# A change to a kernel

A Trainium2 kernel in raw Bass. Each change is traced through the code before it is run; then its result is given, and at the end why.

## The inputs

From the reference program:

~~~python
D_MODEL = 1024
BATCH = 1
SEQ = 256
DEPTH = 2
N_MIXERS = 2
SB_HEADS = 16
SB_HEAD_DIM = D_MODEL // SB_HEADS
Q_BLOCK = 128
RET_HEADS = 8
RET_QK_DIM = D_MODEL // RET_HEADS
RET_V_DIM = 2 * RET_QK_DIM
RET_CHUNK = 128
ROPE_BASE = 10000.0
N_EXPERTS = 16
N_GROUPS = 4
EXPERTS_PER_GROUP = N_EXPERTS // N_GROUPS
TOP_K = 2
D_EXPERT = D_MODEL // 2
N_SB = (DEPTH + 1) // 2
N_RET = DEPTH // 2
DEEPNORM_ALPHA = (2 * DEPTH) ** 0.25
DEEPNORM_BETA = (8 * DEPTH) ** -0.25
LN_EPS = 1e-5
DEPTH_2 = 1
SSM_WIDTH = D_MODEL // 2
SSM_GROUP = 16
SSM_GROUPS = SSM_WIDTH // SSM_GROUP
SSM_STATE = 64
DT_MIN = 1e-3
DT_MAX = 1e-1
ATTN_HEADS = 8
ATTN_KV_HEADS = 2
HEAD_DIM = 64
ATTN_WIDTH = ATTN_HEADS * HEAD_DIM
IDX_HEADS = 8
IDX_DIM = 32
TOPK_MAX = 256
ROPE_THETA = 10000.0
NEG_BIG = -1e30
PEER_HEADS = 8
PEER_KEYS = 128
PEER_EXPERTS = PEER_KEYS * PEER_KEYS
PEER_KEY_DIM = 128
PEER_TOPK = 16
PEER_CHUNK = 128
NORM_EPS = 1e-6
IN_WIDTH = sum(IN_SPLITS)
_drawn_inputs = setup_inputs
def setup_inputs(seed=0):
    out = dict(first_inputs(seed))
    for name, value in second_inputs(seed + 1).items():
        if name != "x":
            out[name + "_2"] = value
    return out
def setup_inputs(seed=0):
    import zlib
    import numpy as np
    out = dict(_drawn_inputs(seed))
    spreads = {}
    factors = {'ret_gn_g': 2.8,
     'a_re_2': 200.0,
     'norm_f_g_2': 22.945,
     'a_im_2': 30.376,
     'log_dt_2': 30.824,
     'b_re_2': 37.92,
     'b_im_2': 37.152,
     'c_re_2': 35.232,
     'c_im_2': 38.168}
    for name, (base, spread) in spreads.items():
        noise = np.random.default_rng([zlib.crc32(name.encode()), seed]).standard_normal(out[name].shape)
        drawn = base * np.exp(spread * noise) if base else spread * noise
        out[name] = __import__('jax').numpy.asarray(drawn.astype(out[name].dtype))
    for name, factor in factors.items():
        out[name] = (out[name] * factor).astype(out[name].dtype)
    return out
~~~

## The kernel

This version passes the check below. Parts that the changes do not touch are left out, as marked.

~~~python
from contextlib import ExitStack
import concourse.bass as bass
import numpy as np
from concourse import mybir
from concourse.alu_op_type import AluOpType as ALU
F32 = mybir.dt.float32
BF16 = mybir.dt.bfloat16
I32 = mybir.dt.int32
F32R = mybir.dt.float32r
U32 = mybir.dt.uint32
ACT = mybir.ActivationFunctionType
AX = mybir.AxisListType
P = 128
T = 256
TT = T // P
D = 1024
# ... lines 17 to 44 left out
MODS = 3 * KD
SPLIT_K = 2 * KD
# ... lines 47 to 53 left out
class Core:
    def __init__(self, nc, ctx, inputs):
# ... lines 56 to 59 left out
        self.bank = ctx.enter_context(nc.psum_tensor("bank", [P, 8, 512], F32))
        self.consts = self.sb("consts", [P, 7, P])
        self.ident = self.consts[:, 0, :]
        self.tri_neg = self.consts[:, 1, :]
        self.ones_neg = self.consts[:, 2, :]
        self.swap128 = self.consts[:, 3, :]
        self.swap64 = self.consts[:, 4, :]
        self.swap32 = self.consts[:, 5, :]
        self.iota = self.consts[:, 6, :]
# ... lines 69 to 103 left out
    K.fetched = max(K.fetched, upto)
def wait_chunk(pe, K, n):
    pe.wait_ge(K.landed[n % RING], 16 * (n // RING + 1))
def feature_product(pe, K, n, xT, bank0, slot=None, land=None):
# ... lines 108 to 116 left out
def token_product(pe, K, n, xT, banks, cols=COLS, kt=KD, start=True, stop=True):
    wait_chunk(pe, K, n)
    w = K.ring[:, n % RING, 0:kt * cols].rearrange("p (k c) -> p k c", k=kt)
    for tt in range(TT):
# ... lines 121 to 126 left out
    def __init__(self, K, scope, name, n0, x=None, x_done=False):
        split = lambda n, shape: scope.enter_context(K.nc.sbuf_tensor(f"{name}_{n}", [P] + shape, F32R))
        self.K, self.n0 = K, n0
# ... lines 130 to 180 left out
        for tt in range(TT):
# ... lines 182 to 207 left out
    K.hT = sb("hT", [P, KD, T])
    K.mod = sb("mod", [P, 3 * D])
    K.ring = sb("ring", [P, RING, CHUNK])
    K.c_row = sb("c_row", [P, D])
    K.mods, K.mod_bias = sb("mods", [P, 4, MODS]), sb("mod_bias", [P, 4, MODS])
    K.ln_cols, K.cols = sb("ln_cols", [P, 2, 4, KD]), sb("cols", [P, 2, KD])
    K.router, K.router_b = sb("router", [P, KD, EXPERTS]), sb("router_b", [P, EXPERTS])
def split_buffers(K, scope):
    K.halves = scope.enter_context(K.nc.sbuf_tensor("halves", [P, 2, KD * T], F32R))
    K.x_hi, K.x_lo = (K.halves[:, i, :].rearrange("p (k t) -> p k t", k=KD) for i in range(2))
class Modulations:
    def __init__(self, K, scope, name, blocks, slots):
        self.K, self.blocks, self.slots = K, blocks, slots
        self.ring = scope.enter_context(K.nc.sbuf_tensor(f"{name}_mod_ring", [P, slots, D], F32))
        self.junk = K.mod[:, D:2 * D].bitcast(BF16).rearrange("p (b k) -> p b k", b=2)
        self.landed = [K.sem(f"{name}_mod_in{i}") for i in range(slots)]
        self.used = K.sem(f"{name}_mod_used")
    def fetch(self, sp, first, last):
        for b in range(first, last):
            if b >= self.slots:
                sp.wait_ge(self.used, b - self.slots + 1)
            row, p = self.blocks[b]
            sp.dma_start(self.ring[:, b % self.slots, :], self.K.A["ada_t"][row, p]).then_inc(self.landed[b % self.slots], 16)
    def fold(self, dve, first, last):
        c_wide = self.K.bank[:, 6:8, :].rearrange("p b c -> p (b c)")
        for b in range(first, last):
            row, p = self.blocks[b]
            dve.wait_ge(self.landed[b % self.slots], 16 * (b // self.slots + 1))
            if b >= 2:
                dve.wait_ge(self.used, b - 1)
            dve.tensor_tensor_reduce(out=self.junk[:, b % 2, :], in0=self.ring[:, b % self.slots, :], in1=c_wide, scale=1.0, scalar=0.0,
                                     op0=ALU.mult, op1=ALU.add, accum_out=self.K.mods[:, row, p:p + 1]).then_inc(self.used, 1)
def norm_columns(dve, c, K, norm, row):
    c.do(dve.tensor_tensor(K.mods[:, row, 0:SPLIT_K], K.mods[:, row, 0:SPLIT_K], K.mod_bias[:, row, 0:SPLIT_K], ALU.add))
    shift, scale = (K.mods[:, row, i:SPLIT_K:2] for i in range(2))
    c.step(dve.tensor_tensor(K.cols[:, 0, :], K.ln_cols[:, 0, norm, :], scale, ALU.mult))
    c.do(dve.tensor_tensor(K.cols[:, 1, :], K.ln_cols[:, 1, norm, :], scale, ALU.mult))
    c.do(dve.tensor_tensor(K.cols[:, 1, :], K.cols[:, 1, :], shift, ALU.add))
class GateRow:
    def __init__(self, K, name, row, banks):
        self.K, self.row, self.banks = K, row, banks
        self.column, self.diagonal, self.made, self.taken = (
            K.sem(f"{name}_gate_{s}") for s in ("column", "diagonal", "made", "taken"))
        self.diag = K.mod[:, 0:D].rearrange("p (k f) -> p k f", k=KD)
    def vector(self, dve):
        gate = self.K.mods[:, self.row, SPLIT_K:MODS]
        dve.tensor_tensor(gate, gate, self.K.mod_bias[:, self.row, SPLIT_K:MODS], ALU.add).then_inc(self.column, 1)
    def scalar_diagonal(self, act, ks=range(KD)):
        act.wait_ge(self.column, 1)
        for k in ks:
            gate = self.K.mods[:, self.row, SPLIT_K + k:SPLIT_K + k + 1]
            act.activation(self.diag[:, k, :], self.K.ident, ACT.Copy, scale=gate).then_inc(self.diagonal, 1)
    def tensor(self, pe):
        pe.wait_ge(self.diagonal, KD)
        for i in range(2):
            pe.matmul(self.K.bank[:, self.banks + i, :], self.K.ones_neg, self.diag[:, 4 * i:4 * i + 4, :], start=True,
                      stop=True).then_inc(self.made, 1)
    def scalar_take(self, act):
        for i in range(2):
# ... lines 267 to 272 stand in the diff
        for k in range(KD):
            out = K.bank[:, (6 + k // 2) % 8, (k % 2) * T + tt * P:(k % 2) * T + (tt + 1) * P]
            last = pe.transpose(out, h[:, tt, k * P:(k + 1) * P], K.ident)
    last.then_inc(turned, 1)
def evacuate_turned(act, K, turned, evac):
    act.wait_ge(turned, 1)
    for b in range(4):
        act.activation(K.hT[:, 2 * b:2 * b + 2, :], K.bank[:, (6 + b) % 8, :].rearrange("p (k t) -> p k t", k=2),
                       ACT.Copy).then_inc(evac, 1)
def router_logits(pe, K, norm, tt):
    pe.wait_ge(norm.h_first, tt + 1)
    pe.wait_ge(norm.h_second, tt + 1)
    for k in range(KD):
        pe.matmul(K.bank[:, 0, tt * EXPERTS:(tt + 1) * EXPERTS], K.hT[:, k, tt * P:(tt + 1) * P], K.router[:, k, :],
                  start=(k == 0), stop=(k == KD - 1))
class LayerNorm:
    def __init__(self, K, scope, name, s, split=False, last=False, by_half=False):
        self.K, self.s, self.split, self.last, self.by_half = K, s, split, last, by_half
        sb = lambda n, shape: scope.enter_context(K.nc.sbuf_tensor(f"{name}_norm_{n}", shape, F32))
        self.stats, self.mv, self.std = sb("stats", [P, TT, 2, 6]), sb("mv", [P, TT, 2]), sb("std", [P, TT])
        self.eps = sb("eps", [P, 1])
# ... lines 294 to 300 stand in the diff
                last = pe.transpose(self.K.bank[:, 4 + 2 * tt + half, k % 4 * P:(k % 4 + 1) * P],
                                    self.K.x[:, tt, k * P:(k + 1) * P], self.K.ident)
            last.then_inc(self.turned, 1)
    def scalar_std(self, act, tt):
        act.wait_ge(self.var_ready, tt + 1)
        act.activation(self.std[:, tt:tt + 1], self.mv[:, tt, 1:2], ACT.Sqrt, bias=self.eps[:]).then_inc(self.std_ready, 1)
    def scalar_take(self, act, tt):
        K, mine = self.K, slice(tt * P, (tt + 1) * P)
        act.wait_ge(self.turned, 2 * tt + 1)
        for k in range(4):
            last = act.activation(K.hT[:, k, mine], K.bank[:, 4 + 2 * tt, k * P:(k + 1) * P], ACT.Identity,
                                  bias=K.cols[:, 1, k:k + 1], scale=K.cols[:, 0, k:k + 1])
        last.then_inc(self.h_first, 1)
        if self.split:
            act.wait_ge(self.y_made, 2 * TT)
            for half, ready in ((0, self.h_first), (1, self.h_second)):
                act.wait_ge(ready, tt + 1)
                ks = slice(4 * half, 4 * half + 4)
                act.activation(K.x_hi[:, ks, mine], K.hT[:, ks, mine], ACT.Copy).then_inc(self.x_high, 1)
    def start(self, dve):
        self.c = Chain(dve, self.chain)
        self.c.step(dve.memset(self.eps[:], LN_EPS))
    def vector_half(self, dve, n, tt, half):
        K, c, s, cols = self.K, self.c, self.s, slice(half * 512, (half + 1) * 512)
        dve.wait_ge(self.y_made, n + 1)
        c.do(dve.tensor_tensor(s[:, tt, cols], K.bank[:, 2 * (1 - half) + tt if self.by_half else 2 * tt + half, :], K.mod[:, 2 * D + half * 512:2 * D + (half + 1) * 512],
                               ALU.mult))
        c.do(dve.scalar_tensor_tensor(s[:, tt, cols], K.x[:, tt, cols], ALPHA, s[:, tt, cols], ALU.mult, ALU.add))
        c.do(dve.bn_stats(self.stats[:, tt, half, :], s[:, tt, cols]))
    def vector_var(self, dve, tt):
        dve.bn_aggr(self.mv[:, tt, :], self.stats[:, tt, :, :]).then_inc(self.var_ready, 1)
    def vector_norm(self, dve, tt):
        K, c, s = self.K, self.c, self.s
        dve.wait_ge(self.std_ready, tt + 1)
        c.do(dve.reciprocal(self.std[:, tt:tt + 1], self.std[:, tt:tt + 1]))
        for half in range(2):
            cols = slice(half * 512, (half + 1) * 512)
            dve.tensor_scalar(K.x[:, tt, cols], s[:, tt, cols], self.mv[:, tt, 0:1], self.std[:, tt:tt + 1], ALU.subtract,
                              ALU.mult).then_inc(self.x_ready, 1)
    def vector_take(self, dve, tt):
        K, c, mine = self.K, self.c, slice(tt * P, (tt + 1) * P)
        dve.wait_ge(self.turned, 2 * tt + 2)
        for k in range(4, KD):
            last = dve.tensor_scalar(K.hT[:, k, mine], K.bank[:, 5 + 2 * tt, (k - 4) * P:(k - 3) * P], K.cols[:, 0, k:k + 1],
                                     K.cols[:, 1, k:k + 1], ALU.mult, ALU.add)
        last.then_inc(self.h_second, 1)
        if self.split:
            for half in range(2):
                dve.wait_ge(self.x_high, 2 * tt + half + 1)
# ... lines 350 to 354 left out
def stick_breaking_stage(K):
# ... lines 356 to 359 left out
    with ExitStack() as stage:
# ... lines 361 to 372 left out
        with ExitStack() as scope, nc.Block() as block:
# ... lines 374 to 399 left out
            def _(pe):
                pe.wait_ge(K.loaded, 32)
                for k in range(KD):
                    for tt in range(TT):
                        out = K.bank[:, k // 2, (k % 2) * T + tt * P:(k % 2) * T + (tt + 1) * P]
                        pe.transpose(out, K.x[:, tt, k * P:(k + 1) * P], K.ident).then_inc(turned, 1)
# ... lines 406 to 454 left out
            def _(act):
                act.dma_start(K.consts[:], K.A["consts"]).then_inc(K.loaded, 16)
# ... lines 457 to 566 left out
                        act.activation(zabs[:, i % NB, :], zabs[:, i % NB, :], ACT.Exp, scale=-1.0).then_inc(soft, 1)
                        act.wait_ge(soft, 2 * i + 1)
                        act.activation(soft_b[:, i % NB, :], zabs[:, i % NB, :], ACT.Ln, bias=1.0).then_inc(soft, 1)
                    h = i - 1
                    if h >= 0:
                        act.wait_ge(s_made, h + 1)
                        if h >= NB:
                            act.wait_ge(o_made, h - NB + 1)
                        act.activation(a_b[:, h % NB, :], sbank(h), ACT.Exp).then_inc(a_made, 1)
            @block.gpsimd
            def _(pool):
                mask = dict(compare_op=ALU.is_gt, fill=0.0, base=0, pattern=[[0, 2], [1, P]], channel_multiplier=-1)
                for i in range(SB_HEADS + 1):
                    if i < SB_HEADS:
                        pool.wait_ge(sp_made, i + 1)
                        d = diagonal(sp_b[:, i % NB, :])
                        pool.affine_select(out=d, in_=d, **mask).then_inc(sp_masked, 1)
                    if i >= 1:
                        pool.wait_ge(a_made, i)
                        d = diagonal(a_b[:, (i - 1) % NB, :])
                        pool.affine_select(out=d, in_=d, **mask).then_inc(a_masked, 1)
        heads.close()
        n_out = START["sb_out"]
        with ExitStack() as scope, nc.Block() as block:
            s = scope.enter_context(nc.sbuf_tensor("sb_norm_s", [P, TT, D], F32))
            norm = LayerNorm(K, scope, "sb", s)
            gate = GateRow(K, "sb", 0, 4)
            chain = K.sem("sb_out_dve")
            @block.sync
            def _(sp):
                mods.fetch(sp, REST + mods.slots, len(FIRST_MODS))
                fetch_chunks(sp, K, next_start("sb_out") + RING)
            @block.tensor
            def _(pe):
                def product(tt, dh):
                    wait_chunk(pe, K, n_out + dh)
                    w = K.ring[:, (n_out + dh) % RING, :].rearrange("p (k c) -> p k c", k=KD)
                    for k in range(KD):
                        last = pe.matmul(K.bank[:, 2 * tt + dh, :], oT[:, k, tt * P:(tt + 1) * P], w[:, k, :],
                                         start=(k == 0), stop=(k == KD - 1))
                    last.then_inc(norm.y_made, 1)
                    if tt == TT - 1:
                        pe.wait_ge(norm.y_made, 2 * tt + dh + 1)
                        pe.sem_inc(K.chunk_used, 1)
                product(0, 0)
                gate.tensor(pe)
                product(0, 1)
                product(1, 0)
                norm.tensor_turn(pe, 0)
# ... lines 616 to 622 stand in the diff
                gate.scalar_diagonal(act)
                gate.scalar_take(act)
                for tt in range(TT):
                    norm.scalar_std(act, tt)
                    norm.scalar_take(act, tt)
            @block.vector
            def _(dve):
                c = Chain(dve, chain)
                dve.wait_ge(mods.used, REST)
                dve.wait_ge(K.small_loaded, 48)
                gate.vector(dve)
                norm_columns(dve, c, K, 0, 1)
                norm.start(dve)
                mods.fold(dve, REST, REST + 5)
                dve.wait_ge(gate.taken, 2)
                norm.vector_half(dve, 0, 0, 0)
                mods.fold(dve, REST + 5, REST + 8)
                norm.vector_half(dve, 1, 0, 1)
                norm.vector_var(dve, 0)
                norm.vector_norm(dve, 0)
                mods.fold(dve, REST + 8, len(FIRST_MODS))
                norm.vector_half(dve, 2, 1, 0)
                norm.vector_take(dve, 0)
                norm.vector_half(dve, 3, 1, 1)
                norm.vector_var(dve, 1)
                norm.vector_norm(dve, 1)
                norm.vector_take(dve, 1)
def moe_stage(K, layer):
    nc = K.nc
    name = f"moe{layer}"
    n0, n_end = START[name], next_start(name)
    s_ = lambda s: K.sem(f"{name}_{s}")
    exp_ready, exp_made, group_ready, ranks_made, weights_ready, flag_ready = (
        s_(s) for s in ("exp_ready", "exp_made", "group", "ranks", "weights", "flag"))
    silu_done, prod_done, hidden_done, chain, spread, copied = (
        s_(s) for s in ("silu", "prod", "hidden", "dve", "spread", "copied"))
    with ExitStack() as stage:
        sb = lambda n, s, dt=F32: stage.enter_context(nc.sbuf_tensor(f"{name}_{n}", s, dt))
        with ExitStack() as dense:
            w_room = dense.enter_context(nc.sbuf_tensor(f"{name}_w_room", [P, EXPERTS * T], F32))
        y_hi = sb("y_hi", [P, GROUPS, D], F32R)
        with ExitStack() as dense:
            room = dense.enter_context(nc.sbuf_tensor(f"{name}_room", [P, EXPERTS * T], F32))
        slots_lo = sb("slots_lo", [P, KD, GROUPS * P], F32R)
        slots_hi = sb("slots_hi", [P, KD, GROUPS * P], F32R)
        h_hi, h_lo = (K.halves[:, i, :].rearrange("p (t d) -> p t d", t=TT) for i in range(2))
        y_lo = K.halves[:].rearrange("p i c -> p (i c)").rearrange("p (g d) -> p g d", g=GROUPS)
        g_row, b_row = K.mod[:, D:2 * D], sb("b_row", [P, D])[:]
        norm = LayerNorm(K, stage, name, room[:, 2 * D:4 * D].rearrange("p (t d) -> p t d", t=TT), split=(layer == 0), last=(layer == 1))
        gate = GateRow(K, name, 2 * layer + 1, 2)
# ... lines 673 to 766 left out
        hi_done, lo_done, q_used, turned, hid_h, hid_l, taken = (
            s_(s) for s in ("hi", "lo", "q_used", "turned", "hid_h", "hid_l", "taken"))
# ... lines 769 to 775 left out
        def tensor_gathered(pe):
# ... lines 777 to 788 left out
            def spread_hot():
                pe.wait_ge(slots_l, KD)
                for g in range(GROUPS):
                    for tt in range(TT):
                        last = pe.transpose(K.bank[:, 4 + g // 2, (g % 2) * T + tt * P:(g % 2) * T + (tt + 1) * P],
                                            hot[:, tt, g, :].bitcast(F32), K.ident)
# ... lines 795 to 821 left out
            def turn_hidden(e):
                pe.wait_ge(hidden_done, e)
                for k in range(4):
                    last = pe.transpose(K.bank[:, 4, k * P:(k + 1) * P], hidden_s[:, k * P:(k + 1) * P], K.ident)
# ... lines 826 to 832 left out
                                             start=(first and r == 0 and q == 0),
                                             stop=(final and r == PER_GROUP - 1 and q == Q - 1))
                    return last
                pe.wait_ge(hid_l, e)
                quarters(c, product)
            def experts(i):
                for r in range(PER_GROUP):
                    e = number(i, r)
                    if r == 0 and i is not None:
                        down_product(chunk(i, -1, 2), PER_GROUP * i + (PER_GROUP - 1), 2)
                    if i is not None or r:
                        pe.wait_ge(silu_done, e)
                    up_product(i, r, 0)
                    if i is None and r == 0:
                        spread_hot()
                    if i is None and r == 1:
                        pe.wait_ge(copied, 1)
                        pe.wait_ge(slot_taken, 1)
                    if i is not None or r:
                        turn_hidden(e)
                    up_product(i, r, 1)
                    if i is None and r == 2:
                        gate.tensor(pe)
                    if r < PER_GROUP - 1 and (i is not None or r):
                        if r == 1 and i is not None:
                            pe.wait_ge(y_low, i + 1)
                        down_product(chunk(i, r, 2), e, (r - 1) % PER_GROUP)
            experts(None)
            for i in range(GROUPS - 1):
                experts(i)
            down_product((LAST_DOWN - 1, 0), EXPERTS - 1, PER_GROUP - 2)
            turn_hidden(EXPERTS)
            down_product((LAST_DOWN, 0), EXPERTS, PER_GROUP - 1)
            pe.wait_ge(gate.taken, 2)
            def scatter(tt, dh, groups):
                for g in groups:
                    for n, half in enumerate((y_hi, y_lo)):
                        last = pe.matmul(K.bank[:, 2 * tt + dh, :], hotT[:, g, tt * P:(tt + 1) * P],
                                         half[:, g, dh * 512:(dh + 1) * 512], start=(g == 0 and n == 0),
                                         stop=(g == GROUPS - 1 and n == 1))
                if g == GROUPS - 1:
                    last.then_inc(norm.y_made, 1)
            for dh in range(2):
                scatter(0, dh, range(GROUPS - 1))
            pe.wait_ge(y_low, GROUPS)
            for dh in range(2):
                scatter(0, dh, (GROUPS - 1,))
            for dh in range(2):
# ... lines 881 to 887 stand in the diff
                for q in range(Q):
                    if q == 0:
                        act.wait_ge(K.landed[at % RING], 16 * (at // RING + 1) if isinstance(c[1], int) else
                                    16 * (3 * PER_GROUP // RING) * c[2] + 16 * (at // RING + 1))
                    act.wait_ge(q_used, Q * c[1] + (Q * c[0] + q + 1))
                    act.activation(w_hi[:, q, :], K.ring[:, at % RING, q * CHUNK // Q:(q + 1) * CHUNK // Q],
                                   ACT.Copy).then_inc(hi_done, 1)
                    if after and q in after:
                        after[q]()
            def of(i, r, m):
                return chunk(i, r, m) + (i,)
            def hidden_high(e):
                act.wait_ge(turned, e)
                act.activation(hid_hi[:], K.bank[:, 4, :], ACT.Copy).then_inc(hid_h, 1)
            def silu_gate(i, r, e):
                c = chunk(i, r, 0)
                act.wait_ge(q_used, Q * c[1] + (Q * c[0] + 2 * Q))
                if i is not None or r:
                    act.wait_ge(hidden_done, e)
                act.activation(gated_s[:], K.bank[:, 0, :], ACT.Silu).then_inc(silu_done, 1)
            def take(g, done):
                act.wait_ge(q_used, done)
                out = y_hi[:, g, :] if isinstance(g, int) else y_hi[:, bass.ds(g, 1), :].rearrange("p o d -> p (o d)")
                act.activation(out, K.bank[:, 6:8, :].rearrange("p b c -> p (b c)"), ACT.Copy).then_inc(taken, 1)
            for k in range(KD):
                act.wait_ge(gathered, k + 1)
                act.activation(slots_hi[:, k, :], K.bank[:, 2 + k % 6, :], ACT.Copy).then_inc(slots_h, 1)
            def take_hot():
                act.wait_ge(made, 1)
                act.activation(hotT[:].rearrange("p g t -> p (g t)"), K.bank[:, 4:6, :].rearrange("p b c -> p (b c)"),
                               ACT.Copy).then_inc(copied, 1)
            def experts(i):
                for r in range(PER_GROUP):
                    e = number(i, r)
                    if r == 0 and i is not None:
                        high(of(i, -1, 2))
                    if r == 0 and i is None:
                        pass
                    elif r == 1 and i is not None:
                        high(of(i, r, 0), {1: lambda: take(i, Q * 3 * PER_GROUP * i + Q * (3 * PER_GROUP + 3))})
                    elif r == 2 and i is None:
                        high(of(i, r, 0), {q: lambda q=q: gate.scalar_diagonal(act, (2 * q, 2 * q + 1)) for q in range(Q)})
                    elif r == 3 and i is None:
                        high(of(i, r, 0), {0: lambda: gate.scalar_take(act)})
                    else:
                        high(of(i, r, 0))
                    after = {2: lambda: silu_gate(i, r, e)}
                    if i is not None or r:
# ... lines 936 to 947 left out
        def vector_gathered(dve, c_):
# ... lines 949 to 966 left out
            def take_low(g):
                dve.wait_ge(taken, g + 1)
# ... lines 969 to 1017 left out
        def tensor_dense(pe):
# ... lines 1019 to 1028 left out
            gate.tensor(pe)
            pe.wait_ge(gate.taken, 2)
            pe.wait_ge(weights_ready, 1)
            for tt in range(TT):
                last = pe.transpose(K.bank[:, 1, tt * P:(tt + 1) * P], comb[:, tt, :], K.ident)
# ... lines 1034 to 1067 left out
        def scalar_dense(act):
# ... lines 1069 to 1074 left out
            gate.scalar_diagonal(act)
            gate.scalar_take(act)
# ... lines 1077 to 1085 left out
        def vector_dense(dve, c):
# ... lines 1087 to 1101 left out
            combine(dve, c)
            dve.wait_ge(made, 1)
            dve.tensor_tensor(diag[:], K.bank[:, 1, 0:T].unsqueeze(1).to_broadcast([P, EXPERTS, T]),
                              K.ident[:, 0:EXPERTS].unsqueeze(2).to_broadcast([P, EXPERTS, T]),
                              ALU.mult).then_inc(wide_ready, 1)
            make_hidden(0, 0, n0 + 2)
            make_hidden(1, 1, n0 + 4)
            with dve.Fori(0, LOOPS) as i:
                for r in range(2):
                    make_hidden(2 * i + (2 + r), r, 6 * i + (n0 + 7 + 3 * r))
        with nc.Block() as block:
            @block.sync
            def _(sp):
                affine_rows(sp, K, 2 * layer, g_row, b_row, rows_in)
                LOOPS = (n_end - n0 - RING) // RING
                assert K.fetched == n0 + RING and (n_end - n0) % RING == 0
                with sp.Fori(0, LOOPS) as i:
                    for j in range(RING):
                        slot = (n0 + j) % RING
                        sp.wait_ge(K.chunk_used, RING * i + (n0 + j + 1))
                        sp.dma_start(K.ring[:, slot, :], K.A["stream"][RING * i + (n0 + RING + j)]).then_inc(K.landed[slot], 16)
                K.fetched = n_end
                fetch_chunks(sp, K, n_end + RING)
                if norm.last:
                    sp.dma_start(K.c_row[:], K.A["norm1_g"].to_broadcast([P, D])).then_inc(gain_in, 16)
                    sp.wait_ge(x_made, 8)
                    affine_rows(sp, K, 2 * layer + 1, g_row, b_row, rows_in)
            @block.gpsimd
            def _(pool):
                pool.wait_ge(rows_in, 32)
                pool.wait_ge(calm, 1)
                pieces = [(tt, slice(c, c + 256)) for tt in range(TT) for c in range(0, D, 256)]
                for tt, cols in pieces:
                    pool.tensor_tensor(K.x[:, tt, cols], K.x[:, tt, cols], g_row[:, cols], ALU.mult).then_inc(scaled, 1)
                for n, (tt, cols) in enumerate(pieces):
                    pool.wait_ge(scaled, n + 1)
                    pool.tensor_tensor(K.x[:, tt, cols], K.x[:, tt, cols], b_row[:, cols], ALU.add).then_inc(x_made, 1)
            @block.tensor
            def _(pe):
                for tt in range(TT):
                    for k in range(KD):
                        last = pe.transpose(K.bank[:, 4 + 2 * tt + k // 4, k % 4 * P:(k % 4 + 1) * P],
                                            K.hT[:, k, tt * P:(tt + 1) * P], K.ident)
                        if k % 4 == 3:
                            last.then_inc(h_turned, 1)
                pe.wait_ge(group_ready, 1)
                pe.matmul(K.bank[:, 1, 0:GROUPS], K.tri_neg, group[:, 0, :], start=True, stop=False)
                pe.matmul(K.bank[:, 1, 0:GROUPS], K.ones_neg, group[:, 1, :], start=False, stop=True)
# ... lines 1150 to 1155 stand in the diff
                    tensor_gathered(pe)
# ... lines 1157 to 1162 stand in the diff
                        for k in range(4 * half, 4 * half + 4):
                            last = pe.transpose(K.bank[:, 4 + n, k % 4 * P:(k % 4 + 1) * P], hn[:, tt, k * P:(k + 1) * P], K.ident)
                        last.then_inc(hn_turned, 1)
            @block.scalar
            def _(act):
                def first_high(quarters):
                    for q in quarters:
                        act.activation(w_hi[:, q, :], K.ring[:, n0 % RING, q * CHUNK // Q:(q + 1) * CHUNK // Q],
                                       ACT.Copy).then_inc(hi_done, 1)
                act.activation(gated_s[:, 0:1], K.ident[:, 0:1], ACT.Exp)
                act.wait_ge(exp_ready, 1)
                act.activation(ex[:], pr[:], ACT.Exp).then_inc(exp_made, 1)
                for n in range(4):
                    act.wait_ge(h_turned, n + 1)
                    act.activation(h_hi[:, n // 2, n % 2 * 512:(n % 2 + 1) * 512], K.bank[:, 4 + n, :], ACT.Copy).then_inc(h_high, 1)
                act.wait_ge(exp_ready, 2)
                act.activation(col[:, 5, :], col[:, 4, :], ACT.Exp).then_inc(exp_made, 1)
                act.wait_ge(K.landed[n0 % RING], 16 * (n0 // RING + 1))
                first_high((0, 1, 2, 3))
                act.wait_ge(flag_ready, 1)
                fits = act.value_load(flag[0:1, 0:1])
                with act.If(fits):
                    scalar_gathered(act)
                with act.Else():
                    scalar_dense(act)
                for tt in range(TT):
                    norm.scalar_std(act, tt)
                    if not norm.last:
                        norm.scalar_take(act, tt)
                if norm.last:
                    for tt in range(TT):
                        act.wait_ge(x_added, tt + 1)
                        act.activation(norm.s[:, tt, :], K.x[:, tt, :], ACT.Square, accum_out=ss[:, tt:tt + 1]).then_inc(squared, 1)
                        act.wait_ge(squared, 2 * tt + 1)
                        act.activation(ss[:, tt:tt + 1], ss[:, tt:tt + 1], ACT.Sqrt, scale=1.0 / D, bias=rms_eps[:]).then_inc(squared, 1)
                    for n in range(2 * TT):
                        tt, half = n // 2, n % 2
                        act.wait_ge(hn_turned, n + 1)
                        act.activation(K.hT[:, 4 * half:4 * half + 4, tt * P:(tt + 1) * P],
                                       K.bank[:, 4 + n, :].rearrange("p (k t) -> p k t", k=4), ACT.Copy).then_inc(hn_taken, 1)
            @block.vector
            def _(dve):
                c = Chain(dve, chain)
                gate.vector(dve)
                route(dve, c)
                fits = dve.value_load(flag[0:1, 0:1])
                steps = c.n
                with dve.If(fits):
                    vector_gathered(dve, c)
# ... lines 1212 to 1220 left out
                dve.wait_ge(gate.taken, 2)
# ... lines 1222 to 1254 left out
def retention_stage(K):
# ... lines 1256 to 1265 left out
    with ExitStack() as stage:
# ... lines 1267 to 1281 left out
        norm = LayerNorm(K, stage, "ret", qkT[:, 0:KD, :].rearrange("p (t k) c -> p t (k c)", t=TT), by_half=True)
        gate = GateRow(K, "ret", 2, 4)
# ... lines 1284 to 1298 left out
        with nc.Block() as block:
# ... lines 1300 to 1317 left out
            def _(pe):
# ... lines 1319 to 1341 left out
                def turn_pair(p):
                    for h in (2 * p, 2 * p + 1):
                        pe.wait_ge(out_ready, h + 1)
                        if p:
                            pe.wait_ge(x_low, h - 1)
                        else:
                            pe.wait_ge(o_copied, RET_HEADS)
                        for half in range(2):
                            for tt in range(TT):
                                last = pe.transpose(K.bank[:, 4 + h % 2, half * T + tt * P:half * T + (tt + 1) * P],
                                                    o[:, tt, h, half * P:(half + 1) * P], K.ident)
                        last.then_inc(turned, 1)
                for j in range(4):
                    if j == 3:
                        pe.wait_ge(act_done, 1)
                        pe.wait_ge(dve_done, 1)
                    products.feature_product(pe, n0 + j, banks_of(j))
                    if j >= 1:
                        swap(2 * (j - 1))
                        swap(2 * (j - 1) + 1)
                for j in range(4, 12):
                    evacuated = 2 if j == 4 else j - 1
                    pe.wait_ge(act_done, evacuated)
                    pe.wait_ge(dve_done, min(evacuated, 8))
                    for i, h in enumerate(heads_of(j)):
                        scores(h)
                        products.token_quarter(pe, n0 + j, i, [source(j, tt) for tt in range(TT)])
                        values(h)
                    for q in range(len(heads_of(j)), products.Q):
                        products.token_quarter(pe, n0 + j, q, [source(j, tt) for tt in range(TT)])
                        if q == 2 and pair_of(j) is not None:
                            turn_pair(pair_of(j))
                    products.retire(pe, n0 + j)
                    if j == 4:
                        swap(6)
                        swap(7)
                for j in range(12, CH):
                    dh, part = divmod(j - 12, 2)
                    if part == 0:
                        pe.wait_ge(act_done, 11 + dh)
                    for q in range(products.Q):
                        if q % 2 == 0:
                            pe.wait_ge(x_low, 4 * part + q + 2)
                        products.token_quarter(pe, n0 + j, q, [K.bank[:, 2 * (1 - dh) + tt, :] for tt in range(TT)],
                                               (x_hi, x_lo), part * KD, start=(part == 0), stop=(part == 1))
                        if q == 2 and pair_of(j) is not None:
                            turn_pair(pair_of(j))
                        if q == 0 and j == 14:
                            gate.tensor(pe)
# ... lines 1391 to 1400 stand in the diff
                    act.wait_ge(o_made, h + 1)
                    act.activation(o[:, :, h, :], K.bank[:, 5, :].rearrange("p (t e) -> p t e", t=TT),
                                   ACT.Copy).then_inc(o_copied, 1)
                def deviations(group):
                    act.wait_ge(var_ready, group + 1)
                    hs = slice(4 * group, 4 * group + 4)
                    act.activation(std[:, hs, :], mv[:, hs, :, 1], ACT.Sqrt, bias=eps[:]).then_inc(std_ready, 1)
                def high_pair(p):
                    for h in (2 * p, 2 * p + 1):
                        act.wait_ge(turned, h + 1)
                        act.activation(x_hi[:, 2 * h:2 * h + 2, :], K.bank[:, 4 + h % 2, :].rearrange("p (k t) -> p k t", k=2),
                                       ACT.Copy).then_inc(x_high, 1)
                products.high(act, n0, True)
                act.wait_ge(turns_ready, 1)
                act.activation(trig, trig, ACT.Sin, scale=TWO_PI).then_inc(trig_ready, 1)
                for j in range(CH):
                    if j == FROM:
                        act.wait_ge(rotated, 8)
                        act.activation(K.bank[:, 6:8, :].rearrange("p b c -> p (b c)"), K.c_row[:], ACT.Copy).then_inc(wide, 1)
                    if j == 13:
                        gate.scalar_diagonal(act)
                    if j == 15:
                        gate.scalar_take(act)
                    for q in range(products.Q):
                        if j + 1 < CH:
                            products.high_quarter(act, n0 + j + 1, q, j + 1 < 4)
                        if q < len(heads_of(j)):
                            copy_values(heads_of(j)[q])
                        if q == 2 and pair_of(j) is not None:
                            high_pair(pair_of(j))
                        if (j, q) in ((7, 2), (9, 1)):
                            deviations((j - 7) // 2)
                    if j < 12:
                        act.wait_ge(K.chunk_used, n0 + j + 1)
                    if j < 4:
                        act.activation(qkT[:, 4 * j:4 * j + 2, :], source(j, 0).rearrange("p (c t) -> p c t", c=2),
                                       ACT.Copy, scale=1.0 if j < 2 else P ** -0.5).then_inc(act_done, 1)
                    elif j < 8:
                        act.activation(v[:, 2 * (j - 4):2 * (j - 3), 0, :], source(j, 0).rearrange("p (h e) -> p h e", h=2),
                                       ACT.Copy).then_inc(act_done, 1)
                    elif j < 12:
                        if j >= 10:
                            act.wait_ge(out_ready, 2 * (j - 9))
                        for i in range(TT):
                            last = act.activation(opened[:, j % 2, i, :], source(j, i), ACT.Silu)
                        last.then_inc(act_done, 1)
                for tt in range(TT):
                    norm.scalar_std(act, tt)
                for tt in range(TT):
                    norm.scalar_take(act, tt)
            @block.vector
            def _(dve):
# ... lines 1453 to 1512 left out
                for j in range(CH):
# ... lines 1514 to 1537 left out
                    if j == 12:
                        gate.vector(dve)
# ... lines 1540 to 1556 left out
                dve.wait_ge(gate.taken, 2)
# ... lines 1558 to 1566 left out
def rms_norm_turn_stage(K, name, gain, before=None, load=None, room=None, out=None):
# ... lines 1568 to 1619 left out
        self.K = K
# ... lines 1621 to 1658 left out
def second_mixer_stage(K, S, queries):
# ... lines 1660 to 1701 left out
    with nc.Block() as block:
# ... lines 1703 to 1744 left out
        def _(pe):
# ... lines 1746 to 1857 left out
            def turn(n):
# ... lines 1859 to 1864 left out
                for h in range(2):
                    for kt in range(tt + 1):
                        m = h * (tt + 1) + kt
                        last = pe.transpose(K.bank[:, 4 + n % 2, m * P:(m + 1) * P], lg[:, n % 2, h, kt * P:(kt + 1) * P], K.ident)
# ... lines 1869 to 1931 left out
            def turn_mixed(tt):
                for half in range(2):
                    pe.wait_ge(m_ready, 2 * tt + half + 1)
                    for k in range(4 * half, 4 * half + 4):
                        last = pe.transpose(K.bank[:, 4 + 2 * tt + half, k % 4 * P:(k % 4 + 1) * P],
                                            gates[:, 0, tt, k * P:(k + 1) * P], K.ident)
# ... lines 1938 to 1947 left out
            def turn_normed(tt):
                for half in range(2):
                    pe.wait_ge(hn_ready, 2 * tt + half + 1)
                    for k in range(4 * half, 4 * half + 4):
                        last = pe.transpose(K.bank[:, 4 + 2 * tt + half, k % 4 * P:(k % 4 + 1) * P], hn[:, tt, k * P:(k + 1) * P],
                                            K.ident)
# ... lines 1954 to 2366 left out
TOP = 16
# ... lines 2368 to 2371 left out
        self.K = K
# ... lines 2373 to 2384 left out
class ExpertKeys:
    HALVES = 3
    def __init__(self, K, stage, route):
        nc, self.K_A = K.nc, K.A
        self.H = stage.enter_context(nc.sbuf_tensor("H", [P, PK, T], F32))
        self.sel = stage.enter_context(nc.sbuf_tensor("sel", [P, 3, TT, P], F32))
        with ExitStack() as later:
            row = lambda n, w=D, dt=F32R: later.enter_context(nc.sbuf_tensor(f"peer_{n}", [P, w], dt))
# ... lines 2393 to 2484 left out
def peer_stage(K, first, scores, scores_scope, h_hi, h_lo, h_scope, over, stage, route, out):
# ... lines 2486 to 2512 left out
    turned, selT_done, a_ready, b_ready, g_made, g_used, taken, ones_made = (
        s_(s) for s in ("turned", "selT", "a_ready", "b_ready", "g_made", "g_used", "taken", "ones"))
# ... lines 2515 to 2525 left out
    with nc.Block() as block:
# ... lines 2527 to 2556 left out
        def _(pe):
# ... lines 2558 to 2579 left out
            for r in range(3):
                pe.wait_ge(exp_done, TT + 1)
                for tt in range(TT):
                    last = pe.transpose(K.bank[:, 5 + r, tt * P:(tt + 1) * P], sel[:, r, tt, :], K.ident)
            last.then_inc(turned, 1)
            with pe.Fori(0, EARLY // (2 * U_SLOTS)) as g:
                for r in range(2 * U_SLOTS):
                    n = g * (2 * U_SLOTS) + (EARLY + r)
                    tile(n, r % U_SLOTS, taken, g * (2 * U_SLOTS) + (r + 1))
                    unit(g * (2 * U_SLOTS) + r, r % 2)
            for r in range(EARLY // (2 * U_SLOTS) * 2 * U_SLOTS, PK - EARLY):
                tile(EARLY + r, r % U_SLOTS, taken, r + 1)
# ... lines 2592 to 2630 left out
        def _(act):
# ... lines 2632 to 2673 left out
            act.wait_ge(taken, U_SLOTS + (PK - EARLY))
# ... lines 2675 to 2687 left out
        def _(dve):
# ... lines 2689 to 2691 left out
            for tt in range(TT):
# ... lines 2693 to 2703 left out
                gate = sel[:, 2, tt, :].rearrange("p (h k) -> p h k", k=TOP)
                dve.tensor_tensor(gate, best[:], wide(best[:, :, 0]), ALU.subtract).then_inc(exp_ready, 1)
# ... lines 2706 to 2720 left out
            for tt in range(TT):
                gate = sel[:, 2, tt, :].rearrange("p (h k) -> p h k", k=TOP)
                dve.wait_ge(exp_done, tt + 1)
                c.do(dve.tensor_reduce(col[:, tt, :], gate, AX.X, ALU.add))
                c.do(dve.reciprocal(col[:, tt, :], col[:, tt, :]))
                c.do(dve.tensor_tensor(gate, gate, wide(col[:, tt, :]), ALU.mult))
# ... lines 2727 to 2729 left out
            dve.sem_inc(taken, U_SLOTS)
# ... lines 2731 to 2744 left out
            def gate_h(m, b):
                at = slice(QT * m, QT * m + QT) if isinstance(m, int) else bass.ds(QT * m, QT)
                dve.wait_ge(g_made, m + 1)
                dve.wait_ge(taken, m + (1 + U_SLOTS))
                h = H[:, :, at]
                dve.tensor_tensor(h, h, K.bank[:, 3 + b, :].rearrange("p (q i) -> p i q", q=QT), ALU.mult).then_inc(g_used, 1)
            def gate_tile(n, i):
# ... lines 2752 to 2754 left out
                dve.tensor_tensor(h, h, K.bank[:, i, 0:T], ALU.mult).then_inc(taken, 1)
# ... lines 2756 to 2803 left out
        K = Core(nc, ctx, inputs)
# ... lines 2805 to 2842 left out
def _modulation_blocks(w):
    shift, scale, gate = (w[:, i * D:(i + 1) * D].reshape(4, KD, P, -1) for i in range(3))
    pairs = np.stack([shift, scale], 2).reshape(4, 2 * KD, P, -1)
    return np.concatenate([pairs, gate], 1)
def _experts(gate, up, down):
    parts = []
    for e in range(EXPERTS):
        parts += [_chunks(gate[e]), _chunks(up[e])]
# ... lines 2851 to 2870 left out
    before = np.exp((n + 1.0 + P - 1.0 - m) * lg)
    return np.concatenate([own, before], 2).astype(np.float32)
def layout(a):
# ... lines 2874 to 2900 left out
    out = {
# ... lines 2902 to 2909 left out
        "consts": np.stack([eye, tri, -np.ones((P, P), np.float32), _swap(128), _swap(64), _swap(32),
# ... lines 2911 to 2945 left out
~~~

## The check

Each version is built for the chip and then run in the instruction-level simulator with its race detector on. The run must end, and the outputs must be finite and agree with the reference within bounds. A version can fail by a data race, a semaphore race, a deadlock, NaN or inf, wrong values, a read of memory that it has not written, or a refusal by the build. The simulator fills memory that was never written with NaN and refuses most reads of bytes that still belong to an earlier tile.

## Change 1, to the kernel above

~~~diff
--- before.py
+++ after.py
@@ -267,6 +267,9 @@
             act.wait_ge(self.made, i + 1)
             act.activation(self.K.mod[:, 2 * D + i * 512:2 * D + (i + 1) * 512], self.K.bank[:, self.banks + i, :], ACT.Copy,
                            scale=-1.0).then_inc(self.taken, 1)
+def occupy(pe, K, bank, times):
+    for _ in range(times):
+        pe.matmul(K.bank[:, bank, :], K.ident, K.consts[:, 0:4, :], start=True, stop=True)
 def turn_tokens(pe, K, h, h_ready, turned):
     for tt in range(TT):
         pe.wait_ge(h_ready, tt + 1)
@@ -294,7 +297,8 @@
         self.y_made, self.chain, self.var_ready, self.std_ready, self.x_ready, self.turned = (
             K.sem(f"{name}_norm_{n}") for n in ("y_made", "dve", "var", "std", "x_ready", "turned"))
         self.h_first, self.h_second, self.x_high = (K.sem(f"{name}_norm_{n}") for n in ("h_first", "h_second", "x_high"))
-    def tensor_turn(self, pe, tt):
+    def tensor_turn(self, pe, tt, occupied=0):
+        occupy(pe, self.K, 6, occupied)
         for half in range(2):
             pe.wait_ge(self.x_ready, 2 * tt + half + 1)
             for k in range(4 * half, 4 * half + 4):
@@ -616,7 +620,8 @@
                 product(1, 1)
                 pe.wait_ge(K.small_loaded, 48)
                 router_logits(pe, K, norm, 0)
-                norm.tensor_turn(pe, 1)
+                norm.tensor_turn(pe, 1, 1)
+                occupy(pe, K, 1, 1)
                 router_logits(pe, K, norm, 1)
             @block.scalar
             def _(act):
@@ -881,7 +886,7 @@
                 scatter(1, dh, range(GROUPS))
             if not norm.last:
                 for tt in range(TT):
-                    norm.tensor_turn(pe, tt)
+                    norm.tensor_turn(pe, tt, 6 * tt)
         def scalar_gathered(act):
             def high(c, after=None):
                 at = n0 + c[0]
@@ -1150,6 +1155,7 @@
                 pe.matmul(K.bank[:, 2, 0:GROUPS], K.tri_neg, group[:, 1, :], start=True, stop=True)
                 pe.matmul(K.bank[:, 3, 0:GROUPS], K.ones_neg, group[:, 0, :], start=True, stop=False)
                 pe.matmul(K.bank[:, 3, 0:GROUPS], K.ones_neg, group[:, 1, :], start=False, stop=True).then_inc(ranks_made, 1)
+                occupy(pe, K, 0, 4)
                 pe.wait_ge(flag_ready, 1)
                 fits = pe.value_load(flag[0:1, 0:1])
                 with pe.If(fits):
@@ -1157,6 +1163,7 @@
                 with pe.Else():
                     tensor_dense(pe)
                 if norm.last:
+                    occupy(pe, K, 4, 10)
                     for n in range(2 * TT):
                         tt, half = n // 2, n % 2
                         pe.wait_ge(hn_ready, n + 1)
@@ -1391,10 +1398,13 @@
                     products.retire(pe, n0 + j)
                     if part:
                         pe.sem_inc(norm.y_made, TT)
+                pe.wait_ge(gate.taken, 2)
+                occupy(pe, K, 4, 5)
                 for tt in range(TT):
                     norm.tensor_turn(pe, tt)
-                for tt in range(TT):
-                    router_logits(pe, K, norm, tt)
+                router_logits(pe, K, norm, 0)
+                occupy(pe, K, 1, 1)
+                router_logits(pe, K, norm, 1)
             @block.scalar
             def _(act):
                 def copy_values(h):
~~~

### Trace

1. The hunks in order.
 - A new function `occupy(pe, K, bank, times)` issues matmuls of `K.ident` with `K.consts[:, 0:4, :]` into all 512 columns of one bank. It has no semaphore.
 - `tensor_turn` gains `occupied=0` and writes bank 6 that many times before its first `x_ready` wait.
 - Stick-breaking output: `tensor_turn(pe, 1, 1)`, one write of bank 6, then `occupy(pe, K, 1, 1)` between the turn and `router_logits(…, 1)`.
 - MoE gathered: `tensor_turn(pe, tt, 6 * tt)`, which is 0 writes, then 6 writes of bank 6.
 - MoE main block: 4 writes of bank 0 after `ranks_made`, before the `flag_ready` wait.
 - MoE last layer: 10 writes of bank 4 before the first `hn_ready` wait.
 - Retention: `pe.wait_ge(gate.taken, 2)`, 5 writes of bank 4, then the router loop unrolled with one write of bank 1 between its halves.

2. Is the new matmul legal? The stationary operand is `[128,128]` fp32. The moving operand is `[128,4,128]`, 512 columns. The output is 512 fp32, exactly one 2 KiB bank. `GateRow.tensor` already issues the same shape: `ones_neg` against `diag[:, 4 * i:4 * i + 4, :]` into `bank[:, …, :]`. Planes 0 to 3 of `consts` are the identity, tri, ones and swap128, filled by the DMA `act.dma_start(K.consts[:], …)` that the first block waits for through `K.loaded`. Every operand is written and finite.

3. Can `start=True` harm an open group? The Trainium skill's PSUM page says such a matmul clears the written bits of its whole bank on the quadrants written. So each target bank must hold no half-finished sum and no result still to be read. That is the test for each site below.

4. Stick-breaking, bank 6. Earlier users: `fold` reads `c_wide`, banks 6 and 7, on the vector engine. Its last call is `mods.fold(dve, REST + 8, len(FIRST_MODS))`. Could the new write reach bank 6 while that fold reads? PE has just run `router_logits(pe, K, norm, 0)`, which waits `h_second >= 1`. That increment comes from the last instruction of `vector_take(dve, 0)`, which stands after the fold and after `vector_half(dve, 2, 1, 0)`. The vector queue is strict FIFO, and `vector_half` ends in chained steps between the two. The old first access to bank 6 was guarded by `x_ready >= 3`, another increment of the same vector stream, so the kind of edge is unchanged and only its position moves earlier. It still lies behind the fold.

5. After that write, the transposes of tt=1 land in banks 6 and 7. PE matmuls start and complete in program order, so the transposed data is last. The readers, `scalar_take` and `vector_take` for tt=1, wait `turned >= 3` and `>= 4`, both raised by the transposes. Bank 6 then holds what it held before.

6. Stick-breaking, bank 1. `product(0, 1)` filled it; `vector_half(dve, 1, 0, 1)` reads bank 2*0+1 = 1. The write follows `tensor_turn(pe, 1, …)`, which waits `x_ready >= 4`; tt=0's two increments come after that read through the `c.do` chain, statistics and `std_ready`. Logits lie in bank 0, columns 0:16 and 16:32, so the bit clear in bank 1 does not touch them. The next stage's first bank-1 matmul has `start=True`.

7. MoE gathered, bank 6, six writes at tt=1. Its earlier contents are the down product, read by `take` on ScalarE (`K.bank[:, 6:8, :]`) and then by the low part in `take_low`, whose body is partly left out but begins `dve.wait_ge(taken, g + 1)`. PE executes `pe.wait_ge(y_low, GROUPS)` before the last scatters, so the take of the last group is over. The turn of tt=0 uses banks 4 and 5; its readers, still possibly active, touch only `bank[:, 4 …]` and `bank[:, 5 …]`. The scatter results sit in banks 0 to 3. Bank 6 is free, and the six writes precede the transposes on the same engine.

8. MoE, bank 0, four writes. This is the sharpest place, because bank 0 still holds the router logits of the previous stage. Who reads them, and is that over? PE reaches the rank matmuls only after `pe.wait_ge(group_ready, 1)`; `group` is a choice made from the logits by `route`, on the vector engine. The exponent step reads `pr[:]` and writes `ex[:]`; `col[:, 4, :]` feeds the second exponent. Both come by way of named tiles rather than from `K.bank[:, 0, …]` in ScalarE's code. The body of `route` is left out, so a second direct read of bank 0 after `group_ready` cannot be ruled out from print, but nothing printed shows one.

9. The rank results stand in banks 1, 2 and 3, and the `h_turned` data in 4 to 7. So bank 0 overlaps with neither the vector reads after `ranks_made` nor ScalarE's `h_hi` copies. On the gathered path the first later user is `up_product` into bank 0 (read into `gated_s`), on the same PE queue. The `ranks_made` increment stays on the third bank's last matmul, ahead of the additions.

10. MoE last layer, bank 4, ten writes ahead of `hn_ready`. On the gathered path bank 4 was last written by `turn_hidden(EXPERTS)`, read by `hidden_high` and by the vector low part. The final `down_product((LAST_DOWN, 0), EXPERTS, …)` contains `pe.wait_ge(hid_l, e)` with e = EXPERTS, so both are finished. `spread_hot` used banks 4 and 5 much earlier, closed by `copied`. The vector engine's `vector_half` reads now running are on banks 0 to 3. The dense path's bank 4 use is left out. Transposes into bank 4 follow on PE, and `hn_turned` is raised by them.

11. Retention, bank 4. Two earlier readers matter. The head transposes in banks 4 and 5 are read into `x_high` and `x_low`; at part=1, q=2 the wait is `x_low >= 4+2+2 = 8`, all eight heads. The gate row then enters banks 4 and 5 at j=14, and ScalarE reads both in `scalar_take` at j=15. Without a wait the new writes would meet that read; the added `pe.wait_ge(gate.taken, 2)` closes it, since `taken` rises once per half.

12. Can that wait hang? `scalar_take` needs `made >= 1` and `2`, both posted by PE at j=14, before the wait. ScalarE's remaining work at j=15 needs only PE increments already issued. The vector engine also waits on `taken`, and nothing in this stage clears it, so a second waiter is harmless.

13. Retention, bank 1. With `by_half`, bank 2*(1-half)+tt = 1 belongs to half 1, tt 1. It is read before `x_ready` reaches 3, and PE has passed `x_ready >= 4` in the second turn. Unrolling the two router calls keeps their order and arguments.

14. Weighing: no new write replaces a value still to be read on the printed lines, and no semaphore count moves. The riskiest access is bank 0 over the logits, closed by `pe.wait_ge(group_ready, 1)` up to the unseen body of `route`; next comes bank 4 in retention, closed by the added `gate.taken` wait. The forecast is that the version passes.

Verdict before the run: it passes the check (chance of passing: 93 in 100).

### Result

The version passed the check. It also gave the right result on a Trainium2 chip.

## Why change 1 passed

A near version failed with a data race:

~~~text
PsumBankConflict: PSUM bank conflict (core 0): PE WRITE(bank) and the earlier Activation READ(bank) both use PSUM bank 4, partitions 0-31, and nothing orders them: the earlier instruction is Activation instruction #538 and engine PE is only synchronized with Activation instructions through #537.
Prior Instruction I-7051 : ACT Activation wait:S[ret_gate_made]>=1 out=[dt.float32@mod_set+2048:[[3072, 128], [1, 512]]] in=[dt.float32@bank_set+2048:[[4096, 128], [1, 512]], 0, -1, 0] func=ActivationFunctionType.Copy  update:S[ret_gate_taken]++1
[cut]
~~~

From that version to this one:

~~~diff
--- before.py
+++ after.py
@@ -299,5 +299,5 @@
         self.h_first, self.h_second, self.x_high = (K.sem(f"{name}_norm_{n}") for n in ("h_first", "h_second", "x_high"))
     def tensor_turn(self, pe, tt, occupied=0):
-        occupy(pe, self.K, 4 + 2 * tt, occupied)
+        occupy(pe, self.K, 6, occupied)
         for half in range(2):
             pe.wait_ge(self.x_ready, 2 * tt + half + 1)
@@ -1399,6 +1399,8 @@
                     if part:
                         pe.sem_inc(norm.y_made, TT)
-                norm.tensor_turn(pe, 0, 5)
-                norm.tensor_turn(pe, 1)
+                pe.wait_ge(gate.taken, 2)
+                occupy(pe, K, 4, 5)
+                for tt in range(TT):
+                    norm.tensor_turn(pe, tt)
                 router_logits(pe, K, norm, 0)
                 occupy(pe, K, 1, 1)
~~~

The place most likely to break is retention's bank 4. `GateRow(K, "ret", 2, 4)` puts the gate row in banks 4 and 5, and `scalar_take` reads them on ScalarE. The new `occupy(pe, K, 4, 5)` follows `pe.wait_ge(gate.taken, 2)`, and `taken` rises once for each of the two reads, so both have completed.

The near version called `norm.tensor_turn(pe, 0, 5)`. There `4 + 2 * tt` is bank 4, and the writes came before the first `x_ready` wait. The message names Activation #538: it waits `S[ret_gate_made]>=1`, reads `bank_set+2048` (4 × 512, bank 4) and updates `ret_gate_taken`. PE was ordered only through #537. The PE instruction is cut from the message; likely it is the first `occupy` matmul.

In the kernel before the change, the first post-product write of bank 4 was a transpose behind `x_ready`. The vector engine raises that only after `dve.wait_ge(gate.taken, 2)`.

The rule, in the message and on the Trainium skill's PSUM page, is that two engines on one bank and quadrant must be ordered. The near version on a chip: not run; that page makes a real collision possible there.

The occupying writes inside the other `tensor_turn` calls go to bank 6 in both versions, behind `h_second` in the stick-breaking stage and behind `y_low` in the gathered path.

The trace in hindsight. The forecast was right. Step 11 decided it: it found the ScalarE read of bank 4, said that "without a wait the new writes would meet that read", and closed it with `gate.taken`. The near run shows exactly that pair. Step 8 rested on the left-out body of `route`, step 10 on the left-out dense use of bank 4, and step 7 on the partly unseen `take_low`. The pass reports no conflict at bank 0 after `group_ready`. It settles bank 6 after `y_low` only if the run took the gathered branch, and the dense-path doubt only if it took the dense one; the branch taken is not printed. Step 14 ranked bank 0 above bank 4 as the riskiest access, while the near failure was at bank 4.

To carry over. When PE writes are added ahead of an existing wait, list the last access, read or write, to that PSUM bank on every other engine. Check that a wait already passed covers that reader's completion, because the later wait may have been the only ordering.
